# A change to a kernel

A Trainium2 kernel in Tile. Each change is traced through the code before it is run; then its result is given, and at the end why.

## The inputs

From the reference program:

~~~python
D_MODEL = 1024
BATCH = 1
SEQ = 1024
DEPTH = 2
N_MIXERS = 2
N_ATTN_LAYERS = (DEPTH + 1) // 2
N_HGRN_LAYERS = DEPTH // 2
ATTN_HEAD_DIM = 64
ATTN_HEADS = D_MODEL // ATTN_HEAD_DIM
DILATED_PATTERNS = ((128, 1), (512, 4), (2048, 16))
N_GROUPS = len(DILATED_PATTERNS)
ROPE_THETA = 10000.0
HGRN_EXPAND = 128
HGRN_HEADS = D_MODEL // HGRN_EXPAND
HGRN_DK = HGRN_EXPAND
HGRN_DV = D_MODEL // HGRN_HEADS
HGRN_CHUNK = 64
D_FF = 4 * D_MODEL
LN_EPS = 1e-5
RMS_EPS = 1e-6
DEEPNORM_ALPHA = (2 * DEPTH) ** 0.25
DEEPNORM_BETA = (8 * DEPTH) ** -0.25
kernel_name = 'hybrid_dilated_attn_hgrn2_deepnorm'
F32 = jnp.float32
_drawn_inputs = setup_inputs
def setup_inputs(seed: int = 0) -> dict:
    key = jax.random.key(seed)
    ks = jax.random.split(key, 13)
    d_attn_in = N_GROUPS * 3 * ATTN_HEADS * ATTN_HEAD_DIM
    d_attn_out = ATTN_HEADS * ATTN_HEAD_DIM
    d_hgrn_in = 2 * HGRN_HEADS * HGRN_DK + HGRN_HEADS * HGRN_DV
    d_hgrn_out = HGRN_HEADS * HGRN_DV
    nrm = lambda k, shape, scale: jax.random.normal(k, shape, F32) * scale
    return {
        'x': nrm(ks[0], (BATCH, SEQ, D_MODEL), 1.0),
        'attn_w_in': nrm(ks[1], (N_ATTN_LAYERS, D_MODEL, d_attn_in), D_MODEL ** -0.5),
        'attn_w_out': nrm(ks[2], (N_ATTN_LAYERS, d_attn_out, D_MODEL), d_attn_out ** -0.5 * DEEPNORM_BETA),
        'hgrn_w_in': nrm(ks[3], (N_HGRN_LAYERS, D_MODEL, d_hgrn_in), D_MODEL ** -0.5),
        'hgrn_w_out': nrm(ks[4], (N_HGRN_LAYERS, d_hgrn_out, D_MODEL), d_hgrn_out ** -0.5 * DEEPNORM_BETA),
        'hgrn_norm_g': 1.0 + nrm(ks[5], (N_HGRN_LAYERS, d_hgrn_out), 0.02),
        'lb_logits': nrm(ks[6], (DEPTH, HGRN_HEADS * HGRN_DK), 0.1),
        'ln_mix_g': 1.0 + nrm(ks[7], (DEPTH, D_MODEL), 0.02),
        'ln_mix_b': nrm(ks[8], (DEPTH, D_MODEL), 0.02),
        'ln_ffn_g': 1.0 + nrm(ks[9], (DEPTH, D_MODEL), 0.02),
        'ln_ffn_b': nrm(ks[10], (DEPTH, D_MODEL), 0.02),
        'ffn_w_up': nrm(ks[11], (DEPTH, D_MODEL, D_FF), D_MODEL ** -0.5),
        'ffn_w_down': nrm(ks[12], (DEPTH, D_FF, D_MODEL), D_FF ** -0.5 * DEEPNORM_BETA),
    }
def setup_inputs(seed=0):
    import zlib
    import numpy as np
    out = dict(_drawn_inputs(seed))
    spreads = {}
    factors = {'hgrn_norm_g': 60.239, 'lb_logits': 8.0}
    for name, (base, spread) in spreads.items():
        noise = np.random.default_rng([zlib.crc32(name.encode()), seed]).standard_normal(out[name].shape)
        drawn = base * np.exp(spread * noise) if base else spread * noise
        out[name] = __import__('jax').numpy.asarray(drawn.astype(out[name].dtype))
    for name, factor in factors.items():
        out[name] = (out[name] * factor).astype(out[name].dtype)
    return out
~~~

## The kernel

This version passes the check below. Parts that the changes do not touch are left out, as marked.

~~~python
import math
from contextlib import ExitStack
import concourse.bass as bass
import concourse.tile as tile
from concourse import mybir
from concourse.masks import make_identity
from concourse._compat import with_exitstack
F32 = mybir.dt.float32
F32R = mybir.dt.float32r
U8 = mybir.dt.uint8
AF = mybir.ActivationFunctionType
ALU = mybir.AluOpType
AX = mybir.AxisListType
P = 128
D = 1024
S = 1024
NK = D // P
HD = 64
NPAIR = 8
DIL = (1, 4, 16)
NG = 3
FF = 4096
NFF = FF // P
ALPHA = 4 ** 0.25
LN_EPS = 1e-5
RMS_EPS = 1e-6
CH = 64
NCH = S // CH
NSLOT = 30
# ... lines 30 to 53 left out
):
    nc = tc.nc
    cp = ctx.enter_context(tc.tile_pool(name="cp", bufs=1))
    xp = ctx.enter_context(tc.tile_pool(name="xp", bufs=1))
    up = ctx.enter_context(tc.tile_pool(name="up", bufs=NSLOT))
    wp = ctx.enter_context(tc.tile_pool(name="wp", bufs=3))
    sp = ctx.enter_context(tc.tile_pool(name="sp", bufs=4))
    ps = ctx.enter_context(tc.tile_pool(name="ps", bufs=1, space=bass.MemoryType.PSUM))
    dp = ctx.enter_context(tc.tile_pool(name="dp", bufs=1, space=bass.MemoryType.DRAM))
    def U(name, dt=F32):
        return up.tile([P, 1024], dt, name=name, tag="u")
    def bank(tag, name):
        return ps.tile([P, 512], F32, name=name, tag=tag, bufs={"mm": 3, "s": 2, "pt": 2, "o": 1}[tag])
    def small(shape, name, bufs=4):
        return sp.tile(shape, F32, name=name, tag=name, bufs=bufs)
    act = nc.scalar.activation
    nc.scalar.preload_act_table_set("natural_log_exp_and_others")
    ident = cp.tile([P, P], F32, name="ident")
    make_identity(nc, ident)
    eps_ln = cp.tile([P, 1], F32, name="eps_ln")
    nc.gpsimd.memset(eps_ln, LN_EPS)
    eps_rms = cp.tile([P, 1], F32, name="eps_rms")
    nc.gpsimd.memset(eps_rms, RMS_EPS)
    one = cp.tile([P, 1], F32, name="one")
    nc.gpsimd.memset(one, 1.0)
    def split(raw, hi, lo):
        act(hi, raw, AF.Copy)
        nc.vector.tensor_sub(lo, raw, hi.bitcast(F32))
    def w_load(ap, name):
        raw = U(name + "r")
        nc.sync.dma_start(raw, ap)
        hi = U(name + "h", F32R)
        lo = U(name + "l", F32R)
        split(raw, hi, lo)
        return hi, lo
    def new_xT(half, name):
        return (xp.tile([P, NK, 512], F32R, name=f"{name}h{half}", tag=f"xh{half}"),
                xp.tile([P, NK, 512], F32R, name=f"{name}l{half}", tag=f"xl{half}"))
    def proj(w, xs):
        wh = w[0].rearrange("p (k c) -> p k c", c=P)
        wl = w[1].rearrange("p (k c) -> p k c", c=P)
        o = bank("mm", "pmm")
        for k in range(NK):
            nc.tensor.matmul(o, wh[:, k], xs[0][:, k], start=k == 0, stop=False)
            nc.tensor.matmul(o, wh[:, k], xs[1][:, k], start=False, stop=False)
            nc.tensor.matmul(o, wl[:, k], xs[0][:, k], start=False, stop=k == NK - 1)
        return o
    def rows(ps_t, a, w, t, dm, ks, start, stop):
        n = len(ks)
        for i, k in enumerate(ks):
            ah, al = a[k]
            wh, wl = w[k]
            c = slice(dm * 512, dm * 512 + 512)
            nc.tensor.matmul(ps_t, ah(t), wh[:, c], start=start and i == 0, stop=False)
            nc.tensor.matmul(ps_t, ah(t), wl[:, c], start=False, stop=False)
            nc.tensor.matmul(ps_t, al(t), wh[:, c], start=False, stop=stop and i == n - 1)
    def bcast_rows(ap, name):
        t = U(name)
        nc.sync.dma_start(t, ap.rearrange("(o d) -> o d", o=1).broadcast_to([P, D]))
        return t
    def ln_math(z, gB, bB):
# ... lines 115 to 130 left out
        nc.gpsimd.tensor_add(z, z, bB)
    def ln_tr(t, z, xs):
        hi, lo = xs[t // 4]
        c = slice((t % 4) * P, (t % 4) * P + P)
        for j in range(2):
            pt = bank("pt", "lnpt")
            for i in range(4):
                k = j * 4 + i
                nc.tensor.transpose(pt[:, i * P:(i + 1) * P], z[:, k * P:(k + 1) * P], ident)
            pv = pt.rearrange("p (k c) -> p k c", c=P)
            act(hi[:, j * 4:j * 4 + 4, c], pv, AF.Copy)
            nc.vector.tensor_sub(lo[:, j * 4:j * 4 + 4, c], pv, hi[:, j * 4:j * 4 + 4, c].bitcast(F32))
    def attention():
        cosT = U("cosT")
        sinT = U("sinT")
        xs = []
        for h in range(2):
            xs.append(new_xT(h, "x"))
        w0 = []
        for h in range(2):
            for kk in range(4):
                raw = U("xraw")
                nc.sync.dma_start(raw, xT[h, :, kk * 1024:(kk + 1) * 1024])
                split(raw.rearrange("p (k c) -> p k c", c=512), xs[h][0][:, kk * 2:kk * 2 + 2],
                      xs[h][1][:, kk * 2:kk * 2 + 2])
                if h == 0 and kk == 0:
                    w0.append(w_load(w_attn[0], "w"))
        nc.sync.dma_start(cosT, cos_t)
        nc.sync.dma_start(sinT, sin_t)
        mask = cp.tile([P, 384], F32, name="mask")
        nc.sync.dma_start(mask, masks)
        ml = cp.tile([P, 2, NG, 256], F32, name="ml")
        nc.gpsimd.memset(ml, 1.0)
        fdram = dp.tile([2 * NPAIR, NG, S], F32, name="fdram")
        mdram = dp.tile([4, 2, NG * 4, S], F32, name="mdram")
        units = [(qd * 2 + pl, g) for qd in range(4) for pl in range(2) for g in range(NG)]
        blocks = []
        for (pr, g) in units:
            for t in range(3):
                blocks.append((g * 3 + t) * NPAIR + pr)
        loaded = {}
        def prefetch(i):
            if i < len(blocks) and i not in loaded:
                loaded[i] = w0[0] if i == 0 else w_load(w_attn[blocks[i]], "w")
        def cls(tl, g):
            d = DIL[g]
            return tl if d == 1 else tl.rearrange("p (r n) -> p n r", r=d)
        def nat(ap, g):
            d = DIL[g]
            return ap if d == 1 else ap.rearrange("p (n r) -> p n r", r=d)
        def rope(e, g, nm):
            rot = U("rot")
            for b4 in range(4):
                o = (b4 ^ 1) * 32
                nc.sync.dma_start(rot[b4 * 32:b4 * 32 + 32, :], e[o:o + 32, :])
            qT = U(nm)
            nc.vector.tensor_mul(cls(qT, g), nat(e, g), nat(cosT, g))
            nc.gpsimd.tensor_mul(rot, rot, sinT)
            nc.vector.tensor_add(cls(qT, g), cls(qT, g), nat(rot, g))
            return qT
        def pieces(pr, g, qT, kT, vT, og, sS):
            hc = g * 4 + (pr % 2) * 2
            st = {}
            def has_prev(b):
                return (g == 0 and b > 0) or (g == 1 and b % 2 == 1)
            def vtrans():
                vn = U("vn")
                for j in range(2):
                    pt = bank("pt", "vpt")
                    for i in range(4):
                        b = j * 4 + i
                        nc.tensor.transpose(pt[:, i * P:(i + 1) * P], vT[:, b * P:(b + 1) * P], ident)
                    nc.vector.tensor_copy(vn[:, j * 512:(j + 1) * 512], pt)
                st["vn"] = vn
            def qk(b0):
                sb = [bank("s", "s").rearrange("p (b k) -> p b k", b=2) for _ in range(2)]
                for j in range(2):
                    b = b0 + j
                    prev = has_prev(b)
                    n = 256 if prev else 128
                    k0 = (b - 1 if prev else b) * P
                    for h in range(2):
                        nc.tensor.matmul(sb[h][:, j, :n], qT[h * HD:(h + 1) * HD, b * P:(b + 1) * P],
                                         kT[h * HD:(h + 1) * HD, k0:k0 + n], start=True, stop=True,
                                         skip_group_check=True)
                for j in range(2):
                    b = b0 + j
                    prev = has_prev(b)
                    n = 256 if prev else 128
                    m = mask[:, 0:256] if prev else (mask[:, 256:384] if g == 2 else mask[:, 128:256])
                    p = wp.tile([P, 2, 256], F32, name="p", tag="p")
# ... lines 222 to 229 left out
            def ptr(b):
                p = st.pop(("p", b))
                nb = 2 if has_prev(b) else 1
                pt = bank("pt", "ppt")
                for h in range(2):
                    for i in range(nb):
                        nc.tensor.transpose(pt[:, (h * nb + i) * P:(h * nb + i + 1) * P],
                                            p[:, h, i * P:(i + 1) * P], ident)
                pts = wp.tile([P, 512], F32, name="pts", tag="pts")
                if b % 2:
                    nc.vector.tensor_copy(pts[:, :2 * nb * P], pt[:, :2 * nb * P])
                else:
                    act(pts[:, :2 * nb * P], pt[:, :2 * nb * P], AF.Copy)
                st["pt", b] = pts
            def pv(b):
                if b % 4 == 0:
                    st["o"] = bank("o", "o")
                o = st["o"]
                pts = st.pop(("pt", b))
                nb = 2 if has_prev(b) else 1
                for i in range(nb):
                    kb = b - nb + 1 + i
                    for h in range(2):
                        nc.tensor.matmul(o[h * HD:(h + 1) * HD, (b % 4) * P:(b % 4 + 1) * P],
                                         st["vn"][:, kb * P + h * HD:kb * P + (h + 1) * HD],
                                         pts[:, (h * nb + i) * P:(h * nb + i + 1) * P],
                                         start=i == 0, stop=i == nb - 1, skip_group_check=True)
                if b % 4 == 3:
                    hb = b // 4
                    d = DIL[g]
                    if d == 1:
                        act(og[:, hb * 512:(hb + 1) * 512], o, AF.Copy)
                    else:
                        r = d // 2
                        act(og.rearrange("p (n r) -> p r n", r=d)[:, hb * r:(hb + 1) * r, :],
                            o.rearrange("p (r n) -> p r n", r=r), AF.Copy)
            return [
                [vtrans, lambda: qk(0)],
                [lambda: ptr(0), lambda: ptr(1), lambda: qk(2)],
                [lambda: pv(0), lambda: pv(1), lambda: ptr(2), lambda: ptr(3), lambda: qk(4)],
                [lambda: pv(2), lambda: pv(3), lambda: ptr(4), lambda: ptr(5), lambda: qk(6)],
                [lambda: pv(4), lambda: pv(5), lambda: ptr(6), lambda: ptr(7)],
                [lambda: pv(6), lambda: pv(7)],
            ]
        def combine_tr(qd, sS):
            pt = bank("pt", "mpt")
            for w in range(2):
                nc.tensor.transpose(pt[:96, w * P:(w + 1) * P], sS[:, w].rearrange("p a b -> p (a b)"), ident)
            sr = wp.tile([96, 256], F32, name="sr", tag="p")
            nc.vector.tensor_copy(sr, pt[:96, 0:256])
            for w in range(2):
                nc.sync.dma_start(mdram[qd, w].rearrange("a (b q) -> (a b) q", q=P), sr[:, w * P:(w + 1) * P])
            for g in range(NG):
                d = DIL[g]
                n = 256 // d
                for w in range(2):
                    for i in range(4):
                        dst = ml[32 * i:32 * i + 4, w, g, :]
                        src = mdram[qd, w, g * 4:g * 4 + 4, :]
                        if d == 1:
                            nc.sync.dma_start(dst, src[:, i * 256:(i + 1) * 256])
                        else:
                            nc.sync.dma_start(dst.rearrange("p (r n) -> p r n", r=d),
                                              src.rearrange("p (r n) -> p r n", r=d)[:, :, i * n:(i + 1) * n])
        def combine(qd, ogs, oN):
            def cv(tl, g):
                d = DIL[g]
                return tl if d == 1 else tl.rearrange("p (r n) -> p n r", r=d)
            m = ml[:, 0]
            l = ml[:, 1]
            v = nc.vector
            mn = wp.tile([P, 256], F32, name="mn", tag="p")
            v.tensor_tensor(nat(mn, 1), nat(m[:, 0], 1), cv(m[:, 1], 1), op=ALU.min)
            v.tensor_tensor(nat(mn, 2), nat(mn, 2), cv(m[:, 2], 2), op=ALU.min)
            for g in range(NG):
                v.tensor_sub(cv(m[:, g], g), nat(mn, g), cv(m[:, g], g))
            act(m, m, AF.Exp)
            v.tensor_mul(l, l, m)
            den = wp.tile([P, 256], F32, name="den", tag="p")
            v.tensor_add(nat(den, 1), nat(l[:, 0], 1), cv(l[:, 1], 1))
            v.tensor_add(nat(den, 2), nat(den, 2), cv(l[:, 2], 2))
            v.reciprocal(den, den)
            for g in range(NG):
                v.tensor_mul(nat(l[:, g], g), cv(m[:, g], g), nat(den, g))
            for q in range(4):
                nc.sync.dma_start(fdram[qd * 4:qd * 4 + 4, :, q * 256:(q + 1) * 256], l[32 * q:32 * q + 4])
        def combine_mul(qd, pl, ogs, oN):
            if True:
                h0 = qd * 4 + pl * 2
                acc = ogs[pl][0]
                for g in range(NG):
                    fb = U("fb")
                    for h in range(2):
                        nc.sync.dma_start(fb[h * HD:(h + 1) * HD, :],
                                          fdram[h0 + h, g:g + 1, :].broadcast_to([HD, S]))
                    eng = nc.gpsimd if g == 1 else nc.vector
                    eng.tensor_mul(ogs[pl][g], ogs[pl][g], fb)
                nc.vector.tensor_add(acc, acc, ogs[pl][2])
                nc.vector.tensor_add(acc, acc, ogs[pl][1])
                oN.append(acc)
        oN = []
        fill = None
        tail = {}
        prefetch(0)
        ui = 0
        for qd in range(4):
            sS = small([P, 2, NG * 4, 8], "stats", 2)
            ogs = [[None] * NG for _ in range(2)]
            for pl in range(2):
                pr = qd * 2 + pl
                for g in range(NG):
                    es = []
                    res = []
                    for t in range(3):
                        bi = ui * 3 + t
                        prefetch(bi + 1)
                        w = loaded[bi]
                        e = U("e" if t < 2 else "vT")
                        for h in range(2):
                            o = proj(w, xs[h])
                            if t < 2:
                                act(e[:, h * 512:(h + 1) * 512], o, AF.Copy)
                            else:
                                d = DIL[g]
                                if d == 1:
                                    act(e[:, h * 512:(h + 1) * 512], o, AF.Copy)
                                else:
                                    n = 512 // d
                                    act(e.rearrange("p (r n) -> p n r", r=d)[:, h * n:(h + 1) * n, :],
                                        o.rearrange("p (n r) -> p n r", r=d), AF.Copy)
                            if fill is not None:
                                for f in fill[t * 2 + h]:
                                    f()
                        res.append(rope(e, g, "qT" if t == 0 else "kT") if t < 2 else e)
                        del loaded[bi]
                    ogs[pl][g] = U("og")
                    fill = pieces(pr, g, *res, ogs[pl][g], sS)
                    for i, f in tail.items():
                        fill[i].append(f)
                    tail = {}
                    ui += 1
            tail = {0: lambda qd=qd, sS=sS: combine_tr(qd, sS), 2: lambda qd=qd, ogs=ogs: combine(qd, ogs, oN),
                    4: lambda qd=qd, ogs=ogs: combine_mul(qd, 0, ogs, oN),
                    5: lambda qd=qd, ogs=ogs: combine_mul(qd, 1, ogs, oN)}
        return oN, fill, tail
    def outproj_ln(w_dram, oN, fill, tail, resid, gB_ap, bB_ap, name):
        a = {}
        w = {}
        xo = [new_xT(h, name + "o") for h in range(2)]
        def split_k(k, h):
            split(oN[k][:, h * 512:(h + 1) * 512], xo[h][0][:, k], xo[h][1][:, k])
        for k in range(NK):
            a[k] = (lambda t, k=k: xo[t // 4][0][:, k, (t % 4) * P:(t % 4) * P + P],
                    lambda t, k=k: xo[t // 4][1][:, k, (t % 4) * P:(t % 4) * P + P])
        for h in range(2):
            for k in range(6):
                if h == 0:
                    w[k] = w_load(w_dram[k], "wo")
                split_k(k, h)
        z = []
        step = 0
        NA = 6
        def load_z(t):
            while len(z) <= min(t, 7):
                zt = U("z")
                nc.sync.dma_start(zt, resid(len(z)))
                z.append(zt)
        load_z(1)
        for t in range(NA):
            load_z(t + 2)
            for dm in range(2):
                o = bank("mm", "pmm")
                rows(o, a, w, t, dm, range(6), True, True)
                c = slice(dm * 512, dm * 512 + 512)
                nc.vector.scalar_tensor_tensor(z[t][:, c], z[t][:, c], ALPHA, o, op0=ALU.mult, op1=ALU.add)
                if step < len(fill):
                    for f in fill[step]:
                        f()
                elif step - len(fill) in tail:
                    tail[step - len(fill)]()
                step += 1
        for k in (6, 7):
            w[k] = w_load(w_dram[k], "wo")
        for h in range(2):
            for k in (6, 7):
                split_k(k, h)
        gB = bcast_rows(gB_ap, "gB")
        bB = bcast_rows(bB_ap, "bB")
        xn = [None, None]
        def tr(t):
            if xn[t // 4] is None:
                xn[t // 4] = new_xT(t // 4, name + "n")
            ln_tr(t, z[t], xn)
        lag = {5: (0, 1), 6: (2, 3), 7: (4, 5)}
        for t in range(8):
            for dm in range(2):
                o = bank("mm", "pmm")
                c = slice(dm * 512, dm * 512 + 512)
                if t < NA:
                    rows(o, a, w, t, dm, (6, 7), True, True)
                    nc.vector.tensor_add(z[t][:, c], o, z[t][:, c])
                else:
                    rows(o, a, w, t, dm, range(8), True, True)
                    nc.vector.scalar_tensor_tensor(z[t][:, c], z[t][:, c], ALPHA, o, op0=ALU.mult, op1=ALU.add)
            ln_math(z[t], gB, bB)
            for u in lag.get(t, ()):
                tr(u)
        xn[1] = xn[1] or new_xT(1, name + "n")
        return z, xn, [lambda: tr(6), lambda: tr(7)]
    def ffn(li, z, xs, late, gB_ap, bB_ap, last):
        wu, wd, hs = {}, {}, {}
        def pre_up(f):
            if f < NFF and f not in wu:
                wu[f] = w_load(w_up[li, f], "wu")
        def pre_down(f):
            if f < NFF and f not in wd:
                wd[f] = w_load(w_down[li, f], "wd")
        def up_evac(f, h, o):
            if h == 0:
                hs[f] = (U("hh", F32R), U("hl", F32R))
            hh, hl = hs[f]
            c = slice(h * 512, (h + 1) * 512)
            r = wp.tile([P, 512], F32, name="r", tag="p")
            act(r, o, AF.Relu)
            nc.gpsimd.tensor_mul(r, r, r)
            act(hh[:, c], r, AF.Copy)
            nc.vector.tensor_sub(hl[:, c], r, hh[:, c].bitcast(F32))
        def up_pair(f0, by_half):
            order = [(f, h) for h in range(2) for f in (f0, f0 + 1)] if by_half else \
                    [(f, h) for f in (f0, f0 + 1) for h in range(2)]
            for f, h in order:
                pre_up(f)
                pre_up(f + 1)
                up_evac(f, h, proj(wu[f], xs[h]))
                if late:
                    late.pop(0)()
            for f in (f0, f0 + 1):
                del wu[f]
        cnt = [0]
        def down(fs, first, done=None):
            a = {}
            for f in fs:
# ... lines 472 to 488 left out
        def tr(t):
            if xn[t // 4] is None:
                xn[t // 4] = new_xT(t // 4, f"f{li}n")
            ln_tr(t, z[t], xn)
        def done(t):
            ln_math(z[t], gB, bB)
            if last:
                nc.sync.dma_start(out[t * P:(t + 1) * P, :], z[t])
            else:
                nc.sync.dma_start(x3d[t * P:(t + 1) * P, :], z[t])
                if t >= 2:
                    tr(t - 2)
# ... lines 501 to 514 left out
    def hgrn_consts():
        lg = cp.tile([P, 2, 8], F32, name="lg")
        nc.sync.dma_start(lg, lb_logits)
        cc = {}
        def c8(name):
            cc[name] = cp.tile([P, 8], F32, name="hc_" + name)
            return cc[name]
        v = nc.vector
        mx = c8("mx")
        v.tensor_tensor(mx, lg[:, 0], lg[:, 1], op=ALU.max)
        e = cp.tile([P, 2, 8], F32, name="hc_e")
        for i in range(2):
            v.tensor_sub(e[:, i], lg[:, i], mx)
        act(e, e, AF.Exp)
        den = c8("den")
        v.tensor_add(den, e[:, 0], e[:, 1])
        v.reciprocal(den, den)
        for i in range(2):
            v.tensor_mul(e[:, i], e[:, i], den)
        lb = c8("lb")
        v.tensor_add(lb, e[:, 0], e[:, 1])
        v.tensor_sub(lb, lb, e[:, 0])
        oml = c8("oml")
        v.tensor_scalar(oml, lb, -1.0, 1.0, op0=ALU.mult, op1=ALU.add)
        def safe_ln(src, name):
            t = c8(name)
            v.tensor_scalar(t, src, 1e-18, None, op0=ALU.max)
            act(t, t, AF.Ln)
            return t
        def cut(t, src, name):
            m = c8(name)
            v.tensor_scalar(m, src, 0.0, None, op0=ALU.is_gt)
            v.tensor_mul(t, t, m)
            v.tensor_scalar(m, m, -1.0, 1e30, op0=ALU.add, op1=ALU.mult)
            v.tensor_add(t, t, m)
        A = safe_ln(lb, "A")
        cut(A, lb, "Am")
        C = safe_ln(oml, "C")
        dd = c8("dd")
        v.tensor_scalar(dd, oml, -1.0, 1.0, op0=ALU.mult, op1=ALU.add)
        iz = c8("iz")
        v.tensor_scalar(iz, dd, 0.0, None, op0=ALU.is_equal)
        v.tensor_scalar(dd, dd, 1e-30, None, op0=ALU.max)
        v.reciprocal(dd, dd)
        v.tensor_mul(dd, dd, lb)
        v.tensor_mul(C, C, dd)
        v.tensor_mul(iz, iz, lb)
        v.tensor_sub(C, C, iz)
        cut(C, oml, "Cm")
        CA = c8("CA")
        v.tensor_sub(CA, C, A)
        g = cp.tile([P, 8], F32, name="hg")
        nc.sync.dma_start(g, hgrn_g)
        cm = cp.tile([P, 512], U8, name="cm")
        cmf = wp.tile([P, 512], F32, name="cmf", tag="p")
        nc.sync.dma_start(cmf, cmask)
        v.tensor_copy(cm, cmf)
        return A, C, CA, g, cm
    def hgrn(xs, late, consts):
# ... lines 574 to 579 left out
        order = [(hd, t) for hd in range(8) for t in (1, 0, 2)]
        loaded = {}
        def prefetch(i):
            if i < len(order) and i not in loaded:
                hd, t = order[i]
                loaded[i] = w_load(w_hgrn[t * 8 + hd], "w")
        def head_pieces(hd, kd, kd2, qd, vT, dec, oNt):
            st = {}
            def trans(src, name):
                d = U(name)
                for j in range(2):
                    pt = bank("pt", "hpt")
                    for i in range(4):
                        b = j * 4 + i
                        nc.tensor.transpose(pt[:, i * P:(i + 1) * P], src[:, b * P:(b + 1) * P], ident)
                    act(d[:, j * 512:(j + 1) * 512], pt, AF.Copy)
                st[name] = d
            def amat(j):
                s = bank("s", "as")
                for i in range(4):
                    t = j * 4 + i
                    nc.tensor.matmul(s[:, i * P:(i + 1) * P], kd[:, t * P:(t + 1) * P], qd[:, t * P:(t + 1) * P],
                                     start=True, stop=True, skip_group_check=True)
                nc.vector.copy_predicated(aTs[j], cm, s)
            def kv(j):
                if j == 0:
                    st["S"] = [U("stA"), U("stB")]
                kb = [bank("s", "kvps") for _ in range(2)]
                cs = [c for c in range(j * 8, j * 8 + 8) if c < NCH - 1]
                for c in cs:
                    r = slice((c % 2) * CH, (c % 2) * CH + CH)
                    t = c // 2
                    nc.tensor.matmul(kb[c % 2][:, (t % 4) * P:(t % 4 + 1) * P], st["k2n"][r, t * P:(t + 1) * P],
                                     st["vn"][r, t * P:(t + 1) * P], start=True, stop=True, skip_group_check=True)
                for c in cs:
                    dst = state(c + 1)
                    kvc = kb[c % 2][:, (c // 2 % 4) * P:(c // 2 % 4 + 1) * P]
                    if c == 0:
                        nc.vector.tensor_copy(dst, kvc)
                    else:
                        nc.vector.scalar_tensor_tensor(dst, state(c), dec[:, c:c + 1], kvc,
                                                       op0=ALU.mult, op1=ALU.add)
            def state(c):
                return st["S"][c // 8][:, (c % 8) * P:(c % 8 + 1) * P]
            def omat(j):
                o = bank("o" if j == 0 else "s", "ho")
                for i in range(4):
                    t = j * 4 + i
                    cs = slice(i * P, (i + 1) * P)
                    nc.tensor.matmul(o[:, cs], aTs[j][:, cs], st["vn"][:, t * P:(t + 1) * P],
                                     start=True, stop=False, skip_group_check=True)
                    for c in (2 * t, 2 * t + 1):
                        if c == 0:
                            continue
                        nc.tensor.matmul(o[(c % 2) * CH:(c % 2) * CH + CH, cs], qd[:, c * CH:(c + 1) * CH],
                                         state(c), start=False, stop=c % 2 == 1, skip_group_check=True)
                sq = wp.tile([P, 512], F32, name="sq", tag="p")
                act(sq, o, AF.Square)
                w = small([P, 4, 4], "rms")
                nc.vector.tensor_reduce(w[:, 0], sq.rearrange("p (t e) -> p t e", e=P), axis=AX.X, op=ALU.add)
                nc.vector.tensor_scalar(w[:, 0], w[:, 0], 1.0 / P, RMS_EPS, op0=ALU.mult, op1=ALU.add)
                act(w[:, 1], w[:, 0], AF.Ln)
                act(w[:, 1], w[:, 1], AF.Exp, scale=-0.5)
                nc.vector.tensor_mul(w[:, 2], w[:, 0], w[:, 1])
                nc.vector.tensor_mul(w[:, 2], w[:, 2], w[:, 1])
                nc.vector.tensor_scalar(w[:, 2], w[:, 2], -0.5, 1.5, op0=ALU.mult, op1=ALU.add)
                nc.vector.tensor_mul(w[:, 3], w[:, 2], w[:, 1])
                on = wp.tile([P, 512], F32, name="on", tag="pts")
                nc.vector.tensor_mul(on.rearrange("p (t e) -> p t e", e=P), o.rearrange("p (t e) -> p t e", e=P),
                                     w[:, 3].unsqueeze(2).broadcast_to([P, 4, P]))
                st["on", j] = on
            def otr(j):
                on = st.pop(("on", j))
                pt = bank("pt", "opt")
                for i in range(4):
                    nc.tensor.transpose(pt[:, i * P:(i + 1) * P], on[:, i * P:(i + 1) * P], ident)
                act(oNt[:, j * 512:(j + 1) * 512], pt, AF.Identity, scale=gT[:, hd:hd + 1])
            return [
                [lambda: trans(vT, "vn"), lambda: trans(kd2, "k2n")],
                [lambda: amat(0), lambda: amat(1)],
                [lambda: kv(0)],
                [lambda: kv(1)],
                [lambda: omat(0), lambda: omat(1)],
                [lambda: otr(0)],
                [lambda: otr(1)],
            ]
        oN = []
        pend = []
        prefetch(0)
        n = 0
        for hd in range(8):
            e = {}
            slots = [(t, h) for t in (1, 0, 2) for h in range(2)]
            if hd == 0:
                slots = [(t, h) for h in range(2) for t in (1, 0, 2)]
                for i in range(3):
                    prefetch(i)
            seen = set()
            cur = {}
            for t, h in slots:
                bi = hd * 3 + (1, 0, 2).index(t)
                prefetch(bi)
                prefetch(bi + 1)
                if t not in e:
                    e[t] = U(("qe", "ze", "vTh")[t])
                o = proj(loaded[bi], xs[h])
                act(e[t][:, h * 512:(h + 1) * 512], o, AF.Copy)
                if pend:
                    for f in pend.pop(0):
                        f()
                if late:
                    late.pop(0)()
                if h == 1 and t == 1:
# ... lines 693 to 707 left out
                    bl = b.rearrange("p (c i) -> p c i", i=CH)[:, :, CH - 1:CH]
                    nc.gpsimd.tensor_add(z, z, b)
                    act(ls, z, AF.Exp, bias=C[:, hd:hd + 1], scale=-1.0)
                    zv = z.rearrange("p (c i) -> p c i", i=CH)
                    nc.vector.tensor_tensor(zv, bl.broadcast_to([P, NCH, CH]), zv, op=ALU.subtract)
                    act(z, z, AF.Exp, bias=C[:, hd:hd + 1])
                    dec = small([P, NCH], "dec", 2)
                    act(dec, bl.rearrange("p c i -> p (c i)"), AF.Exp)
                    cur.update(kd=ls, kd2=z, dec=dec, b=b)
                if h == 1 and t == 0:
# ... lines 718 to 722 left out
                    nc.vector.scalar_tensor_tensor(a3, q, 0.0, a3, op0=ALU.min, op1=ALU.subtract)
                    nc.gpsimd.tensor_add(a3, a3, cur["b"])
                    act(a3, a3, AF.Exp)
                    nc.vector.tensor_mul(q, q, a3)
                    cur["qd"] = q
            for i in range(3):
                del loaded[hd * 3 + i]
            oNt = U("oN")
            oN.append(oNt)
            new = head_pieces(hd, cur["kd"], cur["kd2"], cur["qd"], e[2], cur["dec"], oNt)
            pend = [(pend[i] if i < len(pend) else []) + new[i] for i in range(len(new))]
        return oN, pend, {}
    x3d = dp.tile([S, D], F32, name="x3d")
    oN, fill, tail = attention()
    z, xs, late = outproj_ln(w_attn_out, oN, fill, tail, lambda t: x[t * P:(t + 1) * P, :],
                             ln_mix_g[0], ln_mix_b[0], "a")
    hc = hgrn_consts()
    xs, late = ffn(0, z, xs, late, ln_ffn_g[0], ln_ffn_b[0], False)
    oN, fill, tail = hgrn(xs, late, hc)
    z, xs, late = outproj_ln(w_hgrn_out, oN, fill, tail, lambda t: x3d[t * P:(t + 1) * P, :],
                             ln_mix_g[1], ln_mix_b[1], "h")
    ffn(1, z, xs, late, ln_ffn_g[1], ln_ffn_b[1], True)
def _constants():
    import numpy as np
    f = np.float32
    half = HD // 2
    inv = (f(10000.0) ** (-np.arange(half, dtype=f) * f(2.0 / HD))).astype(f)
    ang = inv[:, None] * np.arange(S, dtype=f)[None, :]
    c, s = np.cos(ang).astype(f), np.sin(ang).astype(f)
    cos_t = np.concatenate([c, c, c, c], 0)
    sin_t = np.concatenate([-s, s, -s, s], 0)
    qi = np.arange(P)[:, None]
    kj = np.arange(P)[None, :]
    neg = f(-1.0e30)
    prev = np.where(kj >= qi, f(0), neg)
    own = np.where(kj <= qi, f(0), neg)
    pk = np.where((kj <= qi) & (kj // 64 == qi // 64), f(0), neg)
    masks = np.concatenate([prev, own, pk], 1).astype(f)
    cm = ((kj >= qi) & (kj // CH == qi // CH)).astype(f)
    cmask = np.tile(cm, (1, 4))
    sm = np.ones((P, S), f)
    sm[:, ::CH] = 0.0
    return {"cos_t": cos_t, "sin_t": sin_t, "masks": masks, "cmask": cmask, "smask": sm}
def _arrays(inputs):
    import numpy as np
    i = {k: np.asarray(v) for k, v in inputs.items()}
    def cols(w):
        n = w.shape[-1] // P
        return w.reshape(NK, P, n, P).transpose(2, 1, 0, 3).reshape(n, P, NK * P)
# ... lines 772 to 791 left out
def kernel(**inputs):
# ... lines 793 to 799 left out
    args = [nc.dram_tensor(k, v.shape, _mybir.dt.from_np(v.dtype), kind="ExternalInput").ap()
            for k, v in arrays.items()]
    o = nc.dram_tensor("out_0_dram", (S, D), F32, kind="ExternalOutput").ap()
# ... lines 803 to 807 left out
~~~

## The check

Each version is built for the chip and then run in the instruction-level simulator with its race detector on. The run must end, and the outputs must be finite and agree with the reference within bounds. A version can fail by a data race, a semaphore race, a deadlock, NaN or inf, wrong values, a read of memory that it has not written, or a refusal by the build. The simulator fills memory that was never written with NaN and refuses most reads of bytes that still belong to an earlier tile. Tile gives a tile its slot at its first write; tiles of one tag take their slots in the order in which the code first writes them, while other ready work may be reordered; a deadlock over slots is found when the kernel is built. The race detector takes semaphore waits and drains, with what follows from them, as order. Queue order serves between TensorE's matmuls and transposes, except in the row-tile case below; on another engine it does not order a compute instruction's write after an earlier compute instruction's read, whatever the distance. It also counts as data races, when nothing orders them, two engines on one PSUM bank and 32-partition quadrant, reads included; two matmuls from different row tiles of one tiling mode into one bank and quadrant; and two Pool instructions in which different Q7 cores both read or both write the same 16 partitions, the cores being counted from each operand's start partition. A wait on an engine's compute instruction covers its earlier compute instructions. Most reads of SBUF or PSUM bytes last written under another tensor's name are refused, padding included.

## Change 1, to the kernel above

~~~diff
--- before.py
+++ after.py
@@ -159,11 +159,9 @@
         nc.sync.dma_start(sinT, sin_t)
         mask = cp.tile([P, 384], F32, name="mask")
         nc.sync.dma_start(mask, masks)
-        ml = cp.tile([P, 2, NG, 256], F32, name="ml")
-        nc.gpsimd.memset(ml, 1.0)
         fdram = dp.tile([2 * NPAIR, NG, S], F32, name="fdram")
-        mdram = dp.tile([4, 2, NG * 4, S], F32, name="mdram")
-        units = [(qd * 2 + pl, g) for qd in range(4) for pl in range(2) for g in range(NG)]
+        mdram = dp.tile([NPAIR, 2, NG * 2, S], F32, name="mdram")
+        units = [(pr, g) for pr in range(NPAIR) for g in range(NG)]
         blocks = []
         for (pr, g) in units:
             for t in range(3):
@@ -189,7 +187,7 @@
             nc.vector.tensor_add(cls(qT, g), cls(qT, g), nat(rot, g))
             return qT
         def pieces(pr, g, qT, kT, vT, og, sS):
-            hc = g * 4 + (pr % 2) * 2
+            hc = g * 2
             st = {}
             def has_prev(b):
                 return (g == 0 and b > 0) or (g == 1 and b % 2 == 1)
@@ -271,108 +269,97 @@
                 [lambda: pv(4), lambda: pv(5), lambda: ptr(6), lambda: ptr(7)],
                 [lambda: pv(6), lambda: pv(7)],
             ]
-        def combine_tr(qd, sS):
+        def combine_tr(pr, sS, ml):
             pt = bank("pt", "mpt")
+            nc.tensor.transpose(pt[:96, 0:P], sS.rearrange("p w a b -> p (w a b)"), ident)
+            sr = wp.tile([96, P], F32, name="sr", tag="p")
+            nc.vector.tensor_copy(sr, pt[:96, 0:P])
+            nc.sync.dma_start(mdram[pr].rearrange("w a (b q) -> (w a b) q", q=P), sr)
             for w in range(2):
-                nc.tensor.transpose(pt[:96, w * P:(w + 1) * P], sS[:, w].rearrange("p a b -> p (a b)"), ident)
-            sr = wp.tile([96, 256], F32, name="sr", tag="p")
-            nc.vector.tensor_copy(sr, pt[:96, 0:256])
-            for w in range(2):
-                nc.sync.dma_start(mdram[qd, w].rearrange("a (b q) -> (a b) q", q=P), sr[:, w * P:(w + 1) * P])
-            for g in range(NG):
-                d = DIL[g]
-                n = 256 // d
-                for w in range(2):
-                    for i in range(4):
-                        dst = ml[32 * i:32 * i + 4, w, g, :]
-                        src = mdram[qd, w, g * 4:g * 4 + 4, :]
-                        if d == 1:
-                            nc.sync.dma_start(dst, src[:, i * 256:(i + 1) * 256])
-                        else:
-                            nc.sync.dma_start(dst.rearrange("p (r n) -> p r n", r=d),
-                                              src.rearrange("p (r n) -> p r n", r=d)[:, :, i * n:(i + 1) * n])
-        def combine(qd, ogs, oN):
+                nc.sync.dma_start(ml[:, w, 0, :], mdram[pr, w, 0:2, :].rearrange("h (i n) -> (h i) n", n=P))
+                for g in range(1, NG):
+                    d = DIL[g]
+                    for h in range(2):
+                        nc.sync.dma_start(
+                            ml[8 * h:8 * h + 8, w, g, :].rearrange("i (r n) -> i r n", r=d),
+                            mdram[pr, w, g * 2 + h, :].rearrange("(r i n) -> i r n", r=d, i=8))
+        def combine(pr, ml):
             def cv(tl, g):
                 d = DIL[g]
                 return tl if d == 1 else tl.rearrange("p (r n) -> p n r", r=d)
             m = ml[:, 0]
             l = ml[:, 1]
             v = nc.vector
-            mn = wp.tile([P, 256], F32, name="mn", tag="p")
+            mn = small([16, P], "mn", 1)
             v.tensor_tensor(nat(mn, 1), nat(m[:, 0], 1), cv(m[:, 1], 1), op=ALU.min)
             v.tensor_tensor(nat(mn, 2), nat(mn, 2), cv(m[:, 2], 2), op=ALU.min)
             for g in range(NG):
                 v.tensor_sub(cv(m[:, g], g), nat(mn, g), cv(m[:, g], g))
             act(m, m, AF.Exp)
             v.tensor_mul(l, l, m)
-            den = wp.tile([P, 256], F32, name="den", tag="p")
+            den = mn
             v.tensor_add(nat(den, 1), nat(l[:, 0], 1), cv(l[:, 1], 1))
             v.tensor_add(nat(den, 2), nat(den, 2), cv(l[:, 2], 2))
             v.reciprocal(den, den)
             for g in range(NG):
                 v.tensor_mul(nat(l[:, g], g), cv(m[:, g], g), nat(den, g))
-            for q in range(4):
-                nc.sync.dma_start(fdram[qd * 4:qd * 4 + 4, :, q * 256:(q + 1) * 256], l[32 * q:32 * q + 4])
-        def combine_mul(qd, pl, ogs, oN):
-            if True:
-                h0 = qd * 4 + pl * 2
-                acc = ogs[pl][0]
-                for g in range(NG):
-                    fb = U("fb")
-                    for h in range(2):
-                        nc.sync.dma_start(fb[h * HD:(h + 1) * HD, :],
-                                          fdram[h0 + h, g:g + 1, :].broadcast_to([HD, S]))
-                    eng = nc.gpsimd if g == 1 else nc.vector
-                    eng.tensor_mul(ogs[pl][g], ogs[pl][g], fb)
-                nc.vector.tensor_add(acc, acc, ogs[pl][2])
-                nc.vector.tensor_add(acc, acc, ogs[pl][1])
-                oN.append(acc)
+            for h in range(2):
+                nc.sync.dma_start(fdram[pr * 2 + h].rearrange("g (i t) -> i g t", i=8), l[8 * h:8 * h + 8])
+        def combine_mul(pr, og, oN):
+            acc = og[0]
+            for g in range(NG):
+                fb = U("fb")
+                f1 = fdram[pr * 2, g]
+                nc.sync.dma_start(fb, bass.AP(tensor=f1.tensor, offset=f1.offset, ap=[[NG * S, 2], [0, HD], [1, S]]))
+                eng = nc.gpsimd if g == 1 else nc.vector
+                eng.tensor_mul(og[g], og[g], fb)
+            nc.vector.tensor_add(acc, acc, og[2])
+            nc.vector.tensor_add(acc, acc, og[1])
+            oN.append(acc)
         oN = []
-        fill = None
-        tail = {}
+        fill = []
+        LAGM, LAGX = 9, 12
         prefetch(0)
         ui = 0
-        for qd in range(4):
-            sS = small([P, 2, NG * 4, 8], "stats", 2)
-            ogs = [[None] * NG for _ in range(2)]
-            for pl in range(2):
-                pr = qd * 2 + pl
-                for g in range(NG):
-                    es = []
-                    res = []
-                    for t in range(3):
-                        bi = ui * 3 + t
-                        prefetch(bi + 1)
-                        w = loaded[bi]
-                        e = U("e" if t < 2 else "vT")
-                        for h in range(2):
-                            o = proj(w, xs[h])
-                            if t < 2:
+        for pr in range(NPAIR):
+            sS = small([P, 2, NG * 2, 8], "stats", 2)
+            ml = small([16, 2, NG, P], "ml", 1)
+            og = [None] * NG
+            for g in range(NG):
+                res = []
+                for t in range(3):
+                    bi = ui * 3 + t
+                    prefetch(bi + 1)
+                    w = loaded[bi]
+                    e = U("e" if t < 2 else "vT")
+                    for h in range(2):
+                        o = proj(w, xs[h])
+                        if t < 2:
+                            act(e[:, h * 512:(h + 1) * 512], o, AF.Copy)
+                        else:
+                            d = DIL[g]
+                            if d == 1:
                                 act(e[:, h * 512:(h + 1) * 512], o, AF.Copy)
                             else:
-                                d = DIL[g]
-                                if d == 1:
-                                    act(e[:, h * 512:(h + 1) * 512], o, AF.Copy)
-                                else:
-                                    n = 512 // d
-                                    act(e.rearrange("p (r n) -> p n r", r=d)[:, h * n:(h + 1) * n, :],
-                                        o.rearrange("p (n r) -> p n r", r=d), AF.Copy)
-                            if fill is not None:
-                                for f in fill[t * 2 + h]:
-                                    f()
-                        res.append(rope(e, g, "qT" if t == 0 else "kT") if t < 2 else e)
-                        del loaded[bi]
-                    ogs[pl][g] = U("og")
-                    fill = pieces(pr, g, *res, ogs[pl][g], sS)
-                    for i, f in tail.items():
-                        fill[i].append(f)
-                    tail = {}
-                    ui += 1
-            tail = {0: lambda qd=qd, sS=sS: combine_tr(qd, sS), 2: lambda qd=qd, ogs=ogs: combine(qd, ogs, oN),
-                    4: lambda qd=qd, ogs=ogs: combine_mul(qd, 0, ogs, oN),
-                    5: lambda qd=qd, ogs=ogs: combine_mul(qd, 1, ogs, oN)}
-        return oN, fill, tail
-    def outproj_ln(w_dram, oN, fill, tail, resid, gB_ap, bB_ap, name):
+                                n = 512 // d
+                                act(e.rearrange("p (r n) -> p n r", r=d)[:, h * n:(h + 1) * n, :],
+                                    o.rearrange("p (n r) -> p n r", r=d), AF.Copy)
+                        for f in fill.pop(0) if fill else []:
+                            f()
+                    res.append(rope(e, g, "qT" if t == 0 else "kT") if t < 2 else e)
+                    del loaded[bi]
+                og[g] = U("og")
+                new = pieces(pr, g, *res, og[g], sS)
+                fill = [(fill[i] if i < len(fill) else []) + (new[i] if i < len(new) else [])
+                        for i in range(max(len(fill), len(new)))]
+                if g == NG - 1:
+                    fill += [[] for _ in range(12)]
+                    fill[6].append(lambda pr=pr, sS=sS, ml=ml: combine_tr(pr, sS, ml))
+                    fill[LAGM].append(lambda pr=pr, ml=ml: combine(pr, ml))
+                    fill[LAGX].append(lambda pr=pr, og=og: combine_mul(pr, og, oN))
+                ui += 1
+        return oN, fill
+    def outproj_ln(w_dram, oN, fill, resid, gB_ap, bB_ap, name):
         a = {}
         w = {}
         xo = [new_xT(h, name + "o") for h in range(2)]
@@ -382,12 +369,11 @@
             a[k] = (lambda t, k=k: xo[t // 4][0][:, k, (t % 4) * P:(t % 4) * P + P],
                     lambda t, k=k: xo[t // 4][1][:, k, (t % 4) * P:(t % 4) * P + P])
         for h in range(2):
-            for k in range(6):
+            for k in range(7):
                 if h == 0:
                     w[k] = w_load(w_dram[k], "wo")
                 split_k(k, h)
         z = []
-        step = 0
         NA = 6
         def load_z(t):
             while len(z) <= min(t, 7):
@@ -399,20 +385,17 @@
             load_z(t + 2)
             for dm in range(2):
                 o = bank("mm", "pmm")
-                rows(o, a, w, t, dm, range(6), True, True)
+                rows(o, a, w, t, dm, range(7), True, True)
                 c = slice(dm * 512, dm * 512 + 512)
                 nc.vector.scalar_tensor_tensor(z[t][:, c], z[t][:, c], ALPHA, o, op0=ALU.mult, op1=ALU.add)
-                if step < len(fill):
-                    for f in fill[step]:
-                        f()
-                elif step - len(fill) in tail:
-                    tail[step - len(fill)]()
-                step += 1
-        for k in (6, 7):
-            w[k] = w_load(w_dram[k], "wo")
+                for f in fill.pop(0) if fill else []:
+                    f()
+        while fill:
+            for f in fill.pop(0):
+                f()
+        w[7] = w_load(w_dram[7], "wo")
         for h in range(2):
-            for k in (6, 7):
-                split_k(k, h)
+            split_k(7, h)
         gB = bcast_rows(gB_ap, "gB")
         bB = bcast_rows(bB_ap, "bB")
         xn = [None, None]
@@ -426,7 +409,7 @@
                 o = bank("mm", "pmm")
                 c = slice(dm * 512, dm * 512 + 512)
                 if t < NA:
-                    rows(o, a, w, t, dm, (6, 7), True, True)
+                    rows(o, a, w, t, dm, (7,), True, True)
                     nc.vector.tensor_add(z[t][:, c], o, z[t][:, c])
                 else:
                     rows(o, a, w, t, dm, range(8), True, True)
@@ -731,15 +714,15 @@
             oN.append(oNt)
             new = head_pieces(hd, cur["kd"], cur["kd2"], cur["qd"], e[2], cur["dec"], oNt)
             pend = [(pend[i] if i < len(pend) else []) + new[i] for i in range(len(new))]
-        return oN, pend, {}
+        return oN, pend
     x3d = dp.tile([S, D], F32, name="x3d")
-    oN, fill, tail = attention()
-    z, xs, late = outproj_ln(w_attn_out, oN, fill, tail, lambda t: x[t * P:(t + 1) * P, :],
+    oN, fill = attention()
+    z, xs, late = outproj_ln(w_attn_out, oN, fill, lambda t: x[t * P:(t + 1) * P, :],
                              ln_mix_g[0], ln_mix_b[0], "a")
     hc = hgrn_consts()
     xs, late = ffn(0, z, xs, late, ln_ffn_g[0], ln_ffn_b[0], False)
-    oN, fill, tail = hgrn(xs, late, hc)
-    z, xs, late = outproj_ln(w_hgrn_out, oN, fill, tail, lambda t: x3d[t * P:(t + 1) * P, :],
+    oN, fill = hgrn(xs, late, hc)
+    z, xs, late = outproj_ln(w_hgrn_out, oN, fill, lambda t: x3d[t * P:(t + 1) * P, :],
                              ln_mix_g[1], ln_mix_b[1], "h")
     ffn(1, z, xs, late, ln_ffn_g[1], ln_ffn_b[1], True)
 def _constants():
~~~

### Trace

1. The hunks, in order.
- `ml` in `cp` and its GpSimd memset go; `mdram` becomes [8, 2, 6, 1024]; `units` is rewritten.
- `hc = g * 2` indexes the new `sS` [128, 2, 6, 8].
- `combine_tr`: one transpose into bank "pt", `sr` [96, 128] under tag "p", one store to `mdram`, ten loads into a per-pair `ml` [16, 2, 3, 128].
- `combine`: `mn` is a `small` tile with bufs 1, `den = mn`, two stores to `fdram`.
- `combine_mul`: one DMA per `fb` with a hand-built DRAM pattern.
- Main loop: `fill` becomes a queue; combine steps sit at positions 6, 9, 12; tags "stats" (2), "ml" (1), "u" (30).
- `outproj_ln`: seven weight blocks and seven `oN` up front, queue drained, then k = 7.
- `hgrn` and the callers drop `tail`.
`pieces`, `hgrn`, `_arrays`, `down`, `ffn`, `ln_math` and `kernel` are partly left out; nothing is guessed about them.

2. Queue timing. Each unit pops six entries. After unit (pr, 2) the queue holds its six pieces plus twelve empties. Unit (pr+1, 0) pops 0 to 5. Unit (pr+1, 1) pops 6 (`combine_tr`) and 9 (`combine`). Unit (pr+1, 2) pops 12 (`combine_mul`) first. New pieces always merge at index 0 to 5, so each unit's pieces run during the next unit. Leftover length at g = 2 is 6, or 6 after 18 − 18 + merges, so `fill[12]` exists. Does `combine_tr` precede a write of `sS`? The last `qk(6)` of (pr, 2) is entry 3, before entry 6. Closed.

3. Does `oN[6]` exist at `split_k(6, h)`? `combine_mul(6)` runs at the first pop of unit (7, 2), inside `attention`. `combine_mul(7)` is entry 12; the `t`, `dm` loop pops 0 to 11 and `while fill` runs 12 before `split_k(7, h)`. For `hgrn`, `oN[6]` is written by `otr(0)`, `otr(1)` of head 6, entries 5 and 6. Each head pops six of seven entries, so `otr(1)` of head 6 is left in `pend[0]` when head 7 ends, merged as `pend[0] + new[0]`.

4. Following that: for head 0, `pend` has 7 entries. Head 1 pops 0 to 5, leaving `[otr(1) of head 0]`, which runs at the first pop of head 2. Likewise head 7 pops entries 0 to 5 of head 6, and `otr(1)` of head 6 is returned in `fill[0]`. `otr(1)` writes `oNt[:, 512:1024]`.

5. In `outproj_ln` for "h", the new loop `for k in range(7)` traces `split_k(6, 1)`, which reads `oN[6][:, 512:1024]`, before the first `fill.pop(0)`. The old loop stopped at k = 5: `otr(1)` of head 5 ran at the first pop of head 7, and k = 6 was split only after the fill had run. Is the read ordered after the write? Dependencies come from trace order; the read is traced first, so the later `act(oNt[:, 512:], ...)` waits for the read rather than feeding it. The tile `oN[6]` has its slot, since `otr(0)` wrote columns 0 to 511 at the sixth pop of head 7. Columns 512 to 1023 of that "u" slot were last written under an earlier tile's name, as all 30 slots have cycled many times. The check refuses such a read. This is certain on every schedule, provided the build and earlier phases succeed. The printed pop, `if pend: for f in pend.pop(0)`, sits once in each of the six `slots` trips; lines 693 to 707 and 718 to 722 lie under `h == 1` branches of gate arithmetic.

6. The build comes first: do the 30 "u" slots suffice? Attention steady state at the start of unit (pr+1, 2): `cosT`, `sinT` 2; finished `oN` up to 6 for pr = 6; `og` of pair 6: 3; `og` of (7, 0): 1; pieces of (7, 1): `qT`, `kT`, `vT`, `vn`, `og` 5; current weights 2, next weights 3; `e` 1; `fb` 1. Total 24, plus `rot` and `qT` later 2. Below 30, and below the old scheme, which held six `og` of a quad.

7. Attention out-projection. Weights k = 0 to 6 stay live to t = 7: 14 slots. `oN[0..6]` are freed after `split_k(k, 1)`. During the h = 0 loop: 14 weights, 1 raw, 7 `oN`, `og` (7, 0) and (7, 1) 2, `qT`, `kT`, `vT` of (7, 2) 3: 27; `cosT`, `sinT` are released after the last rope. Is there a cycle through tags "xh"/"xl"? `xo` needs the last `proj`, which is already traced. Later: 14 weights, `z` 8, three `og`, `fb` 1 gives 26; pieces add up to 4 while `z` is at most 5. Final phase: 16 weights, 8 `z`, raw, `oN[7]`, `gB`, `bB`: 28. It fits.

8. HGRN out-projection at the end of the h = 0 loop: 14 weights, raw 1, `oN[0..6]` 7, head 7's `kd`, `kd2`, `qd`, `vT` 4, gives 26; `aTs` is allocated in left-out lines. After the splits six `oN` go. With t = 1: weights 14, `z` 4, `oN[6]` 1, head 7 inputs 4, `vn`, `k2n` 2, states 2: 27. The margin is narrow, but the printed tiles stay under 30. A slot deadlock is possible, not shown.

9. New DMAs. `sS` flattened is 2·6·8 = 96 columns, matching `pt[:96, 0:P]` and the 96 rows `(w a b)` of `mdram[pr]`. The `ml` loads write partitions 0 to 15 for both w and all g, so the removed memset leaves no unread gap: `combine` reads exactly those bytes. Token i·128 + n'·d + r sits at class position r·(1024/d) + i·(128/d) + n', which is `(r i n)` with i = 8; n' is 32 for d = 4, 8 for d = 16. The `fdram` store puts chunk i at columns i·128. The `fb` source `[[3072, 2], [0, 64], [1, 1024]]` reads heads 2pr and 2pr+1 in bounds; the Trainium skill, "DMA: Bandwidth & Descriptors", states that a source may repeat. Whether the builder accepts a 3-dim source against a 2-dim destination, and tracks the raw pattern against the `fdram` store, the Trainium skill does not say; the pattern keeps `f1.tensor`.

10. `den = mn`: `mn` is last read by the `tensor_sub` loop, then overwritten; Tile orders this on the same tile. All Vector operands start at partition 0. `ml` with bufs 1 is first written at entry 6 of its pair, after the previous pair's stores were traced. New SBUF: 3 KiB for `ml` and 0.5 KiB for `mn`, against 6 KiB removed and 384 B less per "stats" slot. No growth.

11. Ranking. A refusal of the hand-built `fb` DMA or a slot deadlock would come earlier, but neither follows from the printed lines. The read of `oN[6][:, 512:1024]` by `split_k(6, 1)` before `otr(1)` of head 6 follows on every schedule. The forecast is a refused read of another tile's bytes in the HGRN out-projection.

Verdict before the run: it reads memory that it has not written, or goes out of bounds (chance of passing: 4 in 100).

### Result

The version read memory that it had not written, or went out of bounds.

~~~text
RuntimeError: Attempt to read data for sbuf tensor oN_16568 (id: 1528) accessed memory that's potentially conflicting with
  - wr_16569 (line 64, id: 1529)
~~~

## Trying a fix

Step 5 found it: oN_16568 (id 1528) is head 6's oN, read by split_k(6, 1) before otr(1). wr_16569 (id 1529, line 64) is a raw weight tile that w_load named "wr", the slot's earlier holder. The leftover otr(1) must be traced before hgrn returns.

~~~diff
--- before.py
+++ after.py
@@ -715,4 +715,5 @@
             new = head_pieces(hd, cur["kd"], cur["kd2"], cur["qd"], e[2], cur["dec"], oNt)
             pend = [(pend[i] if i < len(pend) else []) + new[i] for i in range(len(new))]
+        pend[0].pop(0)()
         return oN, pend
     x3d = dp.tile([S, D], F32, name="x3d")
~~~

After head 7, pend[0] holds otr(1) of head 6 and then two trans calls. The added line traces only the first, so all 1024 columns of oN[6] are written before either split_k(6, h). No new tile of tag "u" arises and first-write order there is unchanged; one "pt" bank merely comes earlier. Attention already had oN[6] complete. A later fault or race hidden by the stopped run is the remaining risk. Chance of passing: 88 in 100.

The patched version passed the check.

The pass confirms that the missing write of `oN[6]` was the fault and that it hid no second one that the check finds; the patched version was not run on a chip. The patch cures it. "must be traced before hgrn returns" is too strong: any place before `split_k(6, 1)`, as in `outproj_ln`, would do. It gives up running that `otr(1)` between the out-projection's matmuls, and `pend[0].pop(0)()` holds only while seven entries meet six pops.

## Why change 1 failed

A reader sees a deferred write only if the write is traced first, since Tile takes its dependencies from trace order. With `range(6)` the kernel split k = 6 after the fill had run, which protected the upper half of `oN[6]`; `range(7)` took that away. A chip would be harmed too (not run): by the code's order, old weight values would enter the out-projection as head 6's output for tokens 512 to 1023.

The trace in hindsight. Step 5 decided it, after steps 3 and 4 found `otr(1)` of head 6 left in `pend[0]`.

Step 8 counts too much at t = 1. By then entry 0 has made the last use of `vT`, `kd2` and `oN[6]`, and entry 1 that of `kd`, so of head 7's inputs only `qd` is still live. The listed tiles come to 14+4+1+2+2 = 23, not 27, which leaves the conclusion that they stay under 30 unchanged.

The runs settle the open doubts of steps 8 and 9: the build accepted the `fb` DMA and found no slot deadlock. Step 5 rested on left-out lines holding no pop, and step 8 on the unseen `aTs`; the patched version passed with both as they were.

To carry over. When a consumer's up-front loop is widened over tiles filled by a deferred queue, count entries against pops for every caller of that consumer, and check that the last writer of each newly read tile is traced before the read.
